# A change to a kernel

A Trainium2 kernel in Tile for eight cores. Each change is traced through the code before it is run; then its result is given, and at the end why.

## The inputs

From the reference program:

~~~python
D_MODEL = 1024
BATCH = 1
SEQ = 256
DEPTH = 2
GRID_W = 64
NA_HEADS = 8
NA_HEAD_DIM = 64
NA_WIDTH = NA_HEADS * NA_HEAD_DIM
NA_KH_MAX = 8
NA_KW = 16
FN_GROUPS = 8
FN_GROUP_DIM = 64
FN_WIDTH = FN_GROUPS * FN_GROUP_DIM
LRU_BLOCKS = 8
LRU_BLOCK_DIM = 64
LRU_WIDTH = LRU_BLOCKS * LRU_BLOCK_DIM
LRU_C = 8.0
CONV_W = 4
CONV_PAD_LEFT = 2
N_BRANCH = 3
BRANCH_WIDTH = 512
SPLITS = [NA_WIDTH, 2 * NA_WIDTH, 3 * NA_WIDTH, 3 * NA_WIDTH + FN_WIDTH,
          3 * NA_WIDTH + FN_WIDTH + LRU_WIDTH, 3 * NA_WIDTH + FN_WIDTH + 2 * LRU_WIDTH]
IN_COLS = 3 * NA_WIDTH + FN_WIDTH + 2 * LRU_WIDTH + N_BRANCH * D_MODEL
D_FF = 3 * D_MODEL
N_EXPERTS = 8
TOP_K = 2
D_FF_EXPERT = D_FF // TOP_K
N_DENSE = (DEPTH + 1) // 2
N_MOE = DEPTH // 2
RMS_EPS = 1e-6
kernel_name = 'hybrid_na_fnet_rglru_moe_encoder'
_drawn_inputs = setup_float32
def setup_float32(seed: int = 0) -> dict:
    key = jax.random.key(0)
    ks = jax.random.split(key, 24)
    f32 = jnp.float32
    def nrm(kk, shape, scale):
        return jax.random.normal(kk, shape, f32) * scale
    a_c = jax.random.uniform(ks[11], (DEPTH, 2, LRU_WIDTH), f32, 0.9, 0.999)
    a_base = a_c ** (1.0 / LRU_C)
    lru_lambda = jnp.log(a_base) - jnp.log1p(-a_base)
    return {
        'x': nrm(ks[0], (BATCH, SEQ, D_MODEL), 1.0),
        'norm_mix_g': 1.0 + nrm(ks[1], (DEPTH, D_MODEL), 0.02),
        'w_in': nrm(ks[2], (DEPTH, D_MODEL, IN_COLS), D_MODEL ** -0.5),
        'b_in': nrm(ks[3], (DEPTH, IN_COLS), 0.02),
        'na_rpb': nrm(ks[4], (DEPTH, NA_HEADS, 2 * NA_KH_MAX - 1, 2 * NA_KW - 1), 0.02),
        'conv_w': nrm(ks[5], (DEPTH, CONV_W, LRU_WIDTH), CONV_W ** -0.5),
        'conv_b': nrm(ks[6], (DEPTH, LRU_WIDTH), 0.02),
        'lru_wa': nrm(ks[7], (DEPTH, 2, LRU_BLOCKS, LRU_BLOCK_DIM, LRU_BLOCK_DIM), LRU_BLOCK_DIM ** -0.5),
        'lru_ba': nrm(ks[8], (DEPTH, 2, LRU_WIDTH), 0.02),
        'lru_wx': nrm(ks[9], (DEPTH, 2, LRU_BLOCKS, LRU_BLOCK_DIM, LRU_BLOCK_DIM), LRU_BLOCK_DIM ** -0.5),
        'lru_bx': nrm(ks[10], (DEPTH, 2, LRU_WIDTH), 0.02),
        'lru_lambda': lru_lambda,
        'w_branch': nrm(ks[12], (DEPTH, N_BRANCH, BRANCH_WIDTH, D_MODEL), BRANCH_WIDTH ** -0.5),
        'w_out': nrm(ks[13], (DEPTH, D_MODEL, D_MODEL), D_MODEL ** -0.5),
        'norm_ffn_g': 1.0 + nrm(ks[14], (DEPTH, D_MODEL), 0.02),
        'ffn_w_gu': nrm(ks[15], (N_DENSE, D_MODEL, 2 * D_FF), D_MODEL ** -0.5),
        'ffn_w_down': nrm(ks[16], (N_DENSE, D_FF, D_MODEL), D_FF ** -0.5),
        'router_w': nrm(ks[17], (N_MOE, D_MODEL, N_EXPERTS), D_MODEL ** -0.5),
        'moe_w_gu': nrm(ks[18], (N_MOE, N_EXPERTS, D_MODEL, 2 * D_FF_EXPERT), D_MODEL ** -0.5),
        'moe_w_down': nrm(ks[19], (N_MOE, N_EXPERTS, D_FF_EXPERT, D_MODEL), D_FF_EXPERT ** -0.5),
        'final_g': 1.0 + nrm(ks[20], (D_MODEL,), 0.02),
    }
def setup_float32(seed=0):
    import zlib
    import numpy as np
    out = dict(_drawn_inputs(seed))
    spreads = {}
    factors = {'na_rpb': 14.599, 'lru_ba': 26.001, 'lru_bx': 7.631, 'final_g': 8.692}
    for name, (base, spread) in spreads.items():
        noise = np.random.default_rng([zlib.crc32(name.encode()), seed]).standard_normal(out[name].shape)
        drawn = base * np.exp(spread * noise) if base else spread * noise
        out[name] = __import__('jax').numpy.asarray(drawn.astype(out[name].dtype))
    for name, factor in factors.items():
        out[name] = (out[name] * factor).astype(out[name].dtype)
    return out
def setup_inputs():
    return {k: jnp.asarray(v).astype(jnp.bfloat16) for k, v in setup_float32(0).items()}
~~~

## The kernel

This version passes the check below. Parts that the changes do not touch are left out, as marked.

~~~python
import contextlib
import numpy as np
import concourse.bass as bass
from concourse import mybir
BF = mybir.dt.bfloat16
F16 = mybir.dt.float16
F32 = mybir.dt.float32
ALU = mybir.AluOpType
AF = mybir.ActivationFunctionType
RG = [list(range(8))]
ALL = ("core_a", "core_b", "hbm")
CAP = 96
def input_shard_spec():
    return {
        "na_rpb": (None, ALL, None, None),
        "conv_w": (None, None, ALL),
        "conv_b": (None, ALL),
        "lru_wa": (None, None, ALL, None, None),
        "lru_wx": (None, None, ALL, None, None),
        "lru_ba": (None, None, ALL),
        "lru_bx": (None, None, ALL),
# ... lines 22 to 28 stand in the diff
def _tables():
    s = np.arange(256)
    d = np.arange(64)
    cs = np.cos(2 * np.pi * np.outer(s, s) / 256) / 16
    ss = -np.sin(2 * np.pi * np.outer(s, s) / 256) / 16
    cd = np.cos(2 * np.pi * np.outer(d, d) / 64) / 8
    sd = np.sin(2 * np.pi * np.outer(d, d) / 64) / 8
    t = {}
    seq = np.stack([cs, ss], 0).reshape(2, 2, 128, 256)
    t["seq"] = seq.transpose(2, 0, 1, 3).reshape(128, 1024).astype(np.float16)
    cds = np.concatenate([cd, sd], 1)
    p = np.arange(128)
    lt = (p[:, None] < p[None, :]).astype(np.float16)
    t["id"] = np.eye(128, dtype=np.float16)
# ... lines 43 to 51 left out
    t["c16"] = np.concatenate([lt, np.concatenate([cds, cds], 0), ii, sumsel.reshape(128, 64), flip], 1).astype(np.float16)
    g = (p[:, None] % 32 == p[None, :] % 32).astype(np.float32)
    t["c32"] = np.concatenate([np.broadcast_to(np.arange(288), (128, 288)), g], 1).astype(np.float32)
# ... lines 55 to 57 left out
    msk = np.where(ok, 0.0, -1e30).astype(np.float32)
    t["mask"] = np.concatenate([msk, msk], 0)
    oh = np.zeros((8, 128, 16), np.float32)
    for r in range(8):
        oh[r, :, r] = 1
        oh[r, :, 8 + r] = 1
    t["oh"] = oh
    return t
def kernel(tc, ins, outs):
    nc = tc.nc
    out = outs[0]
    T = _tables()
    dr = {k: nc.inline_tensor(v, name="tbl_" + k) for k, v in T.items()}
    pid = nc.partition_id()
    with contextlib.ExitStack() as es:
# ... lines 73 to 79 stand in the diff
            return ap.tile(shape, dt, name=name, tag=tag or name, bufs=bufs)
        def PS(shape=(128, 512), dt=F32):
            return pp.tile(list(shape), dt, name="bank", tag="bank")
        sy, sc, ve, po, pe = nc.sync, nc.scalar, nc.vector, nc.gpsimd, nc.tensor
        def after(dma, inst):
# ... lines 85 to 94 stand in the diff
        wg = [W([128, 8, 3, 128], BF, f"wg{l}") for l in range(2)]
        wb, wo = {}, {}
# ... lines 97 to 148 stand in the diff
        bgr = W([128, 2, 3], BF, "bgr")
        for l in range(2):
# ... lines 151 to 171 stand in the diff
        ve.memset(ones32[:], 1.0)
        half = W([128, 2], F32, "half")
        ve.memset(half[:], -0.5)
        identb = W([128, 128], BF, "identb")
        ve.tensor_copy(identb[:], ident[:])
        gnf = W([128, 8], F32, "gnf")
        ve.tensor_copy(gnf[:], gn[:, 0, :])
        uxp = S([128, 259], F16, "uxp")
        def bcast(*jobs):
            with tc.collective(replica_groups=RG, shared_outs=[j[0] for j in jobs], sems=len(jobs)) as cc:
                incs = []
                for i, (dst, src, pattern, sizes, form) in enumerate(jobs):
                    incs.append(cc.remote_dma_broadcast_einops(dst, src, remote_sem=cc.sems[i], sizes=sizes, **{form: pattern}))
                for i, j in enumerate(jobs):
                    cc.wait_inc(cc.sems[i], incs[i], acquire=[j[0]])
        def r_cols(ssum):
            ms = S([128, 2], F32, "ms")
            ve.tensor_scalar(ms[:], ssum, 1.0 / 1024, 1e-6, ALU.mult, ALU.add)
            rc = S([128, 2], F32, "rc")
            po.tensor_tensor(rc[:], ms[:], half[:], ALU.pow)
            return ms, rc
        def r_row(ms, rc, want_rms):
            dr_ = S([128, 2, 128], F32, "dr")
            for h in range(2):
                ve.tensor_scalar(dr_[:, h, :], ident[:], rc[:, h:h + 1], None, ALU.mult)
            pr = PS()
            pe.matmul(pr[:, 0:256], ones32[:], dr_[:].rearrange("p a b -> p (a b)"), start=True, stop=True)
            r = S([128, 256], F32, "r")
            sc.activation(r[:], pr[:, 0:256], AF.Copy)
            if not want_rms:
                return r, None
            rm_ = S([128, 2], F32, "rmsc")
            ve.tensor_tensor(rm_[:], ms[:], rc[:], ALU.mult)
            dm = S([128, 2, 128], F16, "dm")
            for h in range(2):
                ve.tensor_scalar(dm[:, h, :], ident[:], rm_[:, h:h + 1], None, ALU.mult)
            return r, dm
        def residual(pd, hown, hg, hgs, extra=None):
            x16 = S([128, 256], F16, "x16", bufs=2)
            ve.scalar_tensor_tensor(x16[:], pd, hgs, hg[:], ALU.mult, ALU.add)
            hn = S([128, 256], F32, "hown", bufs=2)
            ve.scalar_tensor_tensor(hn[:], pd, 0.5, hown[:], ALU.mult, ALU.add)
            sq = S([128, 256], BF, "sqo")
            sc.activation(sq[:], hn[:], AF.Square)
            pss = PS()
            for h in range(2):
                pe.matmul(pss[:, h:h + 1], sq[:, h * 128:h * 128 + 128], ones[:, 0:1], start=True, stop=True)
            sso = S([128, 2], F32, "sso")
            ve.tensor_copy(sso[:], pss[:, 0:2])
            xg = S([128, 8, 256], F16, "xg", bufs=2)
# ... lines 222 to 246 stand in the diff
            pc = PS()
            for t in range(4):
# ... lines 249 to 260 stand in the diff
            sc.activation(th[:], tr[:], AF.Tanh, scale=sp4[:, l:l + 1], bias=sp4[:, l:l + 1])
            a2 = S([128, 256], F32, "a2")
            ve.tensor_tensor(a2[:], a[:], a[:], ALU.mult)
# ... lines 264 to 277 stand in the diff
            pS = PS((128, 2, 256))
            for qt in range(2):
                pe.matmul(pS[:, qt, :], qf[0:64, qt * 128:qt * 128 + 128], kg[0:64, :], start=True, stop=True)
            sm = S([128, 2, 256], F32, "sm")
            mx = S([128, 2], F32, "mx")
            for qt in range(2):
                j = 2 - 2 * qt
                ve.tensor_tensor_reduce(sm[:, qt, :], pS[:, qt, :], bias8[:, l, j:j + 4, :].rearrange("p a b -> p (a b)"), 1.0, -3e38, ALU.add, ALU.max, mx[:, qt:qt + 1])
            nm = S([128, 2], F32, "nm")
            ve.tensor_scalar(nm[:], mx[:], -0.125, None, ALU.mult)
            pr_ = S([128, 2, 256], F16, "pr_")
# ... lines 289 to 294 stand in the diff
            po.tensor_scalar(u2[64:128], u2[64:128], 0.044715, 1.0, ALU.mult, ALU.add)
# ... lines 296 to 381 stand in the diff
                s = b * 4 + s4
                for h in range(2):
                    pe.transpose(px[:, s4, h * 128:h * 128 + 128], xt[:, h, s:1024:8], identb[:])
            for s4 in range(4):
                s = b * 4 + s4
                if s4 % 2:
                    sc.activation(xg[:, s, :], px[:, s4, :], AF.Copy, scale=gnf[:, s:s + 1])
                else:
                    ve.tensor_scalar(xg[:, s, :], px[:, s4, :], gnf[:, s:s + 1], None, ALU.mult)
        cwf = W([128, 2, 4], F32, "cwf")
        po.tensor_copy(cwf[:], cw[:])
        cbf = W([128, 2], F32, "cbf")
        po.tensor_copy(cbf[:], cb[:])
        dg = W([128, 2, 4, 128], F16, "dg")
        def make_dg(l, e):
            for t in range(4):
                e.tensor_scalar(dg[0:64, l, t, :], ident[0:64], cwf[0:64, l, t:t + 1], None, ALU.mult)
                e.tensor_scalar(dg[64:128, l, t, :], ident[64:128], cwf[64:128, l, 3 - t:4 - t], None, ALU.mult)
        ve.tensor_copy(wa[0][:, :, 1, :], wa[0][:, :, 0, :])
        make_dg(0, ve)
        po.memset(uxp[:], 0.0)
        bd = W([128, 2, 2, 128], BF, "bd")
        po.memset(bd[:], 0.0)
        for a in range(2):
            po.tensor_copy(bd[a * 64:a * 64 + 64, :, :, a * 64:a * 64 + 64], braw[a * 64:a * 64 + 64])
        lbh = W([128, 3, 2], F32, "lbh")
        po.tensor_scalar(lbh[:], lrp[:], 0.5, None, ALU.mult)
        bgh = W([128, 2, 3], F32, "bgh")
        lf = W([128, 2], F32, "lf")
        po.tensor_copy(lf[:], lrp[:, 0, :])
        neg = W([128, 2], F32, "neg")
        po.tensor_scalar(neg[:], lf[:], -1.0, None, ALU.mult)
# ... lines 414 to 418 left out
        ve.tensor_scalar(den[:], ew[:], 2.0, None, ALU.add)
        ve.reciprocal(den[:], den[:])
# ... lines 421 to 425 left out
        ve.tensor_scalar(poly[:], s2[:], 1.0 / 15, 1.0 / 13, ALU.mult, ALU.add)
        for cc in (11, 9, 7, 5, 3, 1):
            ve.tensor_tensor(poly[:], poly[:], s2[:], ALU.mult)
            ve.tensor_scalar(poly[:], poly[:], 1.0 / cc, None, ALU.add)
# ... lines 430 to 432 left out
        ve.scalar_tensor_tensor(sp4[:], poly[:], 8.0, sp4[:], ALU.mult, ALU.add)
        nsp4 = W([128, 2], F32, "nsp4")
        ve.tensor_scalar(nsp4[:], sp4[:], -1.0, None, ALU.mult)
        brep = W([128, 2, 7, 64], BF, "brep")
        bias8 = W([128, 2, 6, 64], F32, "bias8")
        def prep_layer(l):
            pb = PS()
            for nm, pl in PLACE + [("ux", 1)]:
                pe.matmul(pb[:, pl * 64:pl * 64 + 64], ones[0:1, :], brow[0:1, l, SEG[nm], :], start=True, stop=True)
            sc.activation(brep[:, l].rearrange("p a b -> p (a b)"), pb[:, 0:448], AF.Copy)
            prb = PS((128, 8, 64))
            pe.matmul(prb[:, 0:6, :].rearrange("p a b -> p (a b)"), flip, rb[:, l].rearrange("p a b -> p (a b)"), start=True, stop=True)
            ve.scalar_tensor_tensor(bias8[:, l], prb[:, 0:6, :], 8.0, msk[:].rearrange("p (o c) -> p o c", o=1).to_broadcast([128, 6, 64]), ALU.mult, ALU.add)
        prep_layer(0)
        hown = S([128, 256], F32, "hown", bufs=2)
        px = PS((128, 4, 256), BF)
        for h in range(2):
            pe.transpose(px[:, 0, h * 128:h * 128 + 128], xo[:, h, :], identb[:])
        ve.tensor_copy(hown[:], px[:, 0, :])
        gow = W([128, 2, 2], F32, "gow")
        po.tensor_copy(gow[:], gor[:])
        goh = W([128, 2, 2], F32, "goh")
        po.tensor_scalar(goh[:], gor[:], 0.5, None, ALU.mult)
        po.tensor_scalar(bgh[:], bgr[:], 0.5, None, ALU.mult)
        def make_hg(hown, j, l):
            hg = S([128, 256], F32, "hg")
# ... lines 459 to 534 stand in the diff
        for h in range(2):
            pt = PS((128, 8, 128), F16)
            for s in range(8):
                pe.transpose(pt[:, s, :], xg[:, s, h * 128:h * 128 + 128], ident[:])
            sc.activation(xtok[:, h], pt[:], AF.Copy)
        m8 = S([128, 2, 8], F32, "m8")
        for h in range(2):
            ve.max(m8[:, h, :], lg[:, h, :])
        lo = S([128, 2, 8], F32, "lo")
        ve.tensor_tensor(lo[:], lg[:], oh[:], ALU.mult)
        own = S([128, 2], F32, "own")
        ve.tensor_reduce(own[:], lo[:], axis=mybir.AxisListType.X, op=ALU.add)
        mk = S([128, 2], F16, "mk")
        ve.tensor_tensor(mk[:], own[:], m8[:, :, 1], ALU.is_ge)
        ppos = PS()
        pe.matmul(ppos[:, 0:1], lt, mk[:, 0:1], start=True, stop=True)
        pe.matmul(ppos[:, 1:2], lt, mk[:, 1:2], start=True, stop=False)
        pe.matmul(ppos[:, 1:2], ones[:], mk[:, 0:1], start=False, stop=True)
        pe.matmul(ppos[:, 2:3], ones[:], mk[:, 0:1], start=True, stop=False)
        pe.matmul(ppos[:, 2:3], ones[:], mk[:, 1:2], start=False, stop=True)
# ... lines 555 to 559 left out
        ve.tensor_tensor(rm[:], rc[:], mk[:], ALU.mult)
        d = S([128, 2], F32, "d")
        def combine():
# ... lines 563 to 565 left out
            ve.tensor_tensor(d[:], d[:], rc[:], ALU.mult)
            sc.activation(d[:], d[:], AF.Tanh, scale=0.5)
            ve.tensor_scalar(d[:], d[:], 0.25, 0.25, ALU.mult, ALU.add)
            ve.tensor_tensor(d[:], d[:], mk[:], ALU.mult)
        def gather(c0):
            pg = S([128, 2, CAP], F16, "pg")
            for h in range(2):
                ve.tensor_scalar(pg[:, h, :], iota[:, c0:c0 + CAP], pos[:, h:h + 1], rm[:, h:h + 1], ALU.is_equal, ALU.mult)
            xsel = S([128, 8, CAP], F16, "xsel")
            for b in range(2):
                pxs = PS((128, 4, 128))
                for s4 in range(4):
                    s = 4 * b + s4
                    for h in range(2):
                        pe.matmul(pxs[:, s4, 0:CAP], xtok[:, h, s, :], pg[:, h, :], start=(h == 0), stop=(h == 1))
                if b:
                    sc.activation(xsel[:, 4:8, :], pxs[:, :, 0:CAP], AF.Copy)
# ... lines 583 to 585 left out
        def scatter_matrix(c0):
            pcw = S([128, 2, CAP], F16, "pcw")
            ppc = PS((128, 1024), F16)
            for h in range(2):
                ve.tensor_scalar(pcw[:, h, :], iota[:, c0:c0 + CAP], pos[:, h:h + 1], d[:, h:h + 1], ALU.is_equal, ALU.mult)
                pe.transpose(ppc[0:CAP, h * 128:h * 128 + 128], pcw[:, h, :], ident[:])
# ... lines 592 to 594 left out
        def expert_up(xsel):
            ae = S([128, 12, CAP], F16, "ae")
            for m in range(6):
                pm = PS((128, 4, 128))
                for j in range(4):
                    col = (j // 2) * 1536 + m * 256 + (j % 2) * 128
                    for s in range(8):
                        pe.matmul(pm[:, j, 0:CAP], mgu[:, s, col:col + 128], xsel[:, s, :], start=(s == 0), stop=(s == 7))
                t = S([128, 2, CAP], F16, "te", bufs=2)
                sc.activation(t[:], pm[:, 0:2, 0:CAP], AF.Tanh, scale=0.5)
                g2 = S([128, 2, CAP], F16, "g2", bufs=2)
                ve.scalar_tensor_tensor(g2[:], t[:], 1.0, pm[:, 0:2, 0:CAP], ALU.add, ALU.mult)
                ve.tensor_tensor(ae[:, 2 * m:2 * m + 2, :], g2[:], pm[:, 2:4, 0:CAP], ALU.mult)
            return ae
        def expert_down(ae, pct, e, put):
            ye = S([128, 512], F16, "ye", bufs=2)
            py = PS()
            for i in range(12):
                pe.matmul(py[0:CAP, :], ae[:, i, :], mdn[i][:, e * 512:e * 512 + 512], start=(i == 0), stop=(i == 11))
            sc.activation(ye[0:CAP, 0:256], py[0:CAP, 0:256], AF.Copy)
            ve.tensor_copy(ye[0:CAP, 256:512], py[0:CAP, 256:512])
            for h in range(2):
                pq = PS()
# ... lines 618 to 623 left out
        po.tensor_copy(h16[:], hown[:])
        hres = S([128, 8, 32], F16, "hres")
        bcast((hres[:], h16[:], "R p (S m) -> S p R m", {"m": 32}, "rearrange"))
        ae = expert_up(xsel)
        parts = [S([128, 2, 512], F16, f"part{e}", tag=f"pa{e}") for e in range(2)]
        rcm = S([128, 2, 2, 512], F16, "rcm", tag="rcv")
        def put_copy(e, h, pq):
            if h:
                sc.activation(parts[e][:, h, :], pq[:], AF.Copy)
            else:
                ve.tensor_copy(parts[e][:, h, :], pq[:])
        pz = PS()
        for e in range(2):
            expert_down(ae, pct, e, put_copy)
            bcast((rcm[:, e], parts[e][:], "R (S p) h d -> S (R p) h d", None, "rearrange"))
        for g in range(4):
            for q in range(2):
                pe.matmul(pz[g * 32:g * 32 + 32, q * 128:q * 128 + 128], hres[:, 2 * g + q, :], ident[:], start=(q == 0), stop=False, tile_position=(0, g * 32))
# ... lines 642 to 646 left out
        pn = PS()
        pe.matmul(pn[:, 0:1], grp, zs[:], start=True, stop=True)
        zr = S([128, 1], F32, "zr")
        ve.tensor_scalar(zr[:], pn[:, 0:1], 1.0 / 1024, 1e-6, ALU.mult, ALU.add)
        po.tensor_tensor(zr[:], zr[:], half[:, 0:1], ALU.pow)
        fin = S([128, 256], BF, "fin")
        ve.scalar_tensor_tensor(fin[:], pz[:, 0:256], zr[:], fg[:], ALU.mult, ALU.mult)
        fall = S([128, 8, 256], BF, "fall", tag="mall")
        bcast((fall[:], fin[:], "R p f -> S p R f", None, "repeat"))
        ov = out[0].rearrange("(r m) (g f) -> g m r f", r=8, g=4)
        for g in range(4):
            e = sy if g % 2 else sc
            e.dma_start(out=ov[g], in_=fall[g * 32:g * 32 + 32])
~~~

## The check

Each version is built for the chip and then run in the instruction-level simulator with its race detector on. The run must end, and the outputs must be finite and agree with the reference within bounds. A version can fail by a data race, a semaphore race, a deadlock, NaN or inf, wrong values, a read of memory that it has not written, or a refusal by the build. The simulator fills memory that was never written with NaN and refuses most reads of bytes that still belong to an earlier tile. Tile gives a tile its slot at its first write; tiles of one tag take their slots in the order in which the code first writes them, while other ready work may be reordered; a deadlock over slots is found when the kernel is built.

## Change 1, to the kernel above

~~~diff
--- before.py
+++ after.py
@@ -22,7 +22,7 @@
         "lru_lambda": (None, None, ALL),
         "w_branch": (None, None, None, ALL),
         "w_out": (None, None, ALL),
-        "ffn_w_down": (None, ALL, None),
+        "ffn_w_down": (None, None, ALL),
         "moe_w_gu": (None, ALL, None, None),
         "moe_w_down": (None, ALL, None, None),
     }
@@ -73,7 +73,8 @@
         es.enter_context(nc.allow_non_contiguous_dma(reason="small parameter loads"))
         wp = es.enter_context(tc.sbuf_pool(name="wp", bufs=1))
         ap = es.enter_context(tc.sbuf_pool(name="ap", bufs=1))
-        pp = es.enter_context(tc.psum_pool(name="pp", bufs=8))
+        pp = es.enter_context(tc.psum_pool(name="pp", bufs=7))
+        pw = es.enter_context(tc.psum_pool(name="pw", bufs=1))
         def W(shape, dt, name, tag=None):
             return wp.tile(shape, dt, name=name, tag=tag or name)
         def S(shape, dt, name, bufs=1, tag=None):
@@ -85,10 +86,10 @@
             tc.add_manual_dep(dma.ins, inst.ins.name,
                               mybir.DependencyInfo(mybir.DependencyClass.Sync, mybir.DependencyReason.DATA))
         ident = W([128, 128], F16, "ident")
+        xt = S([128, 2, 1024], BF, "xt", tag="rcv")
+        for h in range(2):
+            sy.dma_start(out=xt[:, h], in_=ins["x"][0, h * 128:h * 128 + 128, :])
         sc.dma_start(out=ident[:], in_=dr["id"][:, :])
-        xt = S([128, 2, 1024], BF, "xt", tag="rcv")
-        for h in range(2):
-            sy.dma_start(out=xt[:, h], in_=ins["x"][0, h * 128:h * 128 + 128, :])
         gn = W([128, 2, 8], BF, "gn")
         sc.dma_start(out=gn[:], in_=ins["norm_mix_g"].rearrange("l (p s) -> p l s", s=8))
         wa = [W([128, 8, 7, 64], BF, f"wa{l}") for l in range(2)]
@@ -97,52 +98,54 @@
         SEG = {"q": 0, "k": 1, "v": 2, "uf": 3, "ux": 4, "ug": 5}
         PLACE = [("ux", 0), ("q", 2), ("uf", 3), ("k", 4), ("ug", 5), ("v", 6)]
         win = [ins["w_in"][l].rearrange("(p s) c -> p s c", s=8) for l in range(2)]
-        def load_wa(l, names):
-            return [sy.dma_start(out=wa[l][:, :, pl, :], in_=win[l][:, :, bass.ds(pid * 64 + SEG[nm] * 512, 64)])
-                    for nm, pl in PLACE if nm in names]
-        def load_wg(l):
-            return [sy.dma_start(out=wg[l][:, :, k, :], in_=win[l][:, :, bass.ds(pid * 128 + 3072 + k * 1024, 128)])
-                    for k in range(3)]
-        def load_mix(l):
+        def load_wa(l, nm):
+            pl = dict(PLACE)[nm]
+            return sy.dma_start(out=wa[l][:, :, pl, :], in_=win[l][:, :, bass.ds(pid * 64 + SEG[nm] * 512, 64)])
+        def load_wg(l, k):
+            return sy.dma_start(out=wg[l][:, :, k, :], in_=win[l][:, :, bass.ds(pid * 128 + 3072 + k * 1024, 128)])
+        def load_wb(l):
             wb[l] = W([128, 3, 4, 128], BF, f"wb{l}", tag="wb")
+            return sy.dma_start(out=wb[l][:], in_=ins["w_branch"][l].rearrange("k (p s) c -> p k s c", s=4))
+        def load_wo(l):
             wo[l] = W([128, 8, 128], BF, f"wo{l}", tag="wo")
-            return [sy.dma_start(out=wb[l][:], in_=ins["w_branch"][l].rearrange("k (p s) c -> p k s c", s=4)),
-                    sy.dma_start(out=wo[l][:], in_=ins["w_out"][l].rearrange("(p s) c -> p s c", s=8))]
-        load_wa(0, ("ux",))
-        brow = W([1, 2, 6, 64], BF, "brow")
-        for l in range(2):
-            sc.dma_start(out=brow[:, l], in_=ins["b_in"][l:l + 1, 0:3072].rearrange("o (g r) -> o g r", g=6)[:, :, bass.ds(pid * 64, 64)])
+            return sy.dma_start(out=wo[l][:], in_=ins["w_out"][l].rearrange("(p s) c -> p s c", s=8))
         cw = W([128, 2, 4], BF, "cw")
         cb = W([128, 2], BF, "cb")
         for h in range(2):
-            sc.dma_start(out=cw[h * 64:h * 64 + 64], in_=ins["conv_w"].rearrange("l t d -> d l t"))
-            sc.dma_start(out=cb[h * 64:h * 64 + 64], in_=ins["conv_b"].rearrange("l d -> d l"))
-        load_wa(0, ("q", "uf"))
+            po.dma_start(out=cw[h * 64:h * 64 + 64], in_=ins["conv_w"].rearrange("l t d -> d l t"))
         braw = W([128, 2, 2, 64], BF, "braw")
         for j, nm in enumerate(("lru_wa", "lru_wx")):
-            sc.dma_start(out=braw[:, j], in_=ins[nm].rearrange("l a o c d -> (a o c) l d"))
+            po.dma_start(out=braw[:, j], in_=ins[nm].rearrange("l a o c d -> (a o c) l d"))
         lrp = W([128, 3, 2], BF, "lrp")
         for j, nm in enumerate(("lru_lambda", "lru_ba", "lru_bx")):
-            sc.dma_start(out=lrp[:, j, :], in_=ins[nm].rearrange("l a d -> (a d) l"))
-        load_wa(0, ("k", "ug", "v"))
+            po.dma_start(out=lrp[:, j, :], in_=ins[nm].rearrange("l a d -> (a d) l"))
+        for h in range(2):
+            po.dma_start(out=cb[h * 64:h * 64 + 64], in_=ins["conv_b"].rearrange("l d -> d l"))
+        brow = W([1, 2, 6, 64], BF, "brow")
+        load_wa(0, "ux")
+        sy.dma_start(out=brow[:, 0], in_=ins["b_in"][0:1, 0:3072].rearrange("o (g r) -> o g r", g=6)[:, :, bass.ds(pid * 64, 64)])
+        for nm in ("q", "uf", "k", "ug", "v"):
+            load_wa(0, nm)
         c16 = W([128, 576], F16, "c16")
-        sc.dma_start(out=c16[:], in_=dr["c16"][:, :])
+        sy.dma_start(out=c16[:], in_=dr["c16"][:, :])
         lt, cds, ii, sumsel, flip = (c16[:, 0:128], c16[:, 128:256], c16[:, 256:384].rearrange("p (h m) -> p h m", h=2),
                                      c16[:, 384:448].rearrange("p (h m) -> p h m", h=2), c16[:, 448:576])
         msk = W([128, 64], F32, "msk")
-        sc.dma_start(out=msk[:], in_=dr["mask"][:, :])
+        sy.dma_start(out=msk[:], in_=dr["mask"][:, :])
         rb = W([128, 2, 6, 64], BF, "rb")
         rpt = ins["na_rpb"][0, 0, :, :].tensor
-        for l in range(2):
-            for h in range(2):
-                src = bass.AP(rpt, l * 465 + (5 - h) * 31 - 48, [[1, 64], [31, 6], [1, 64]])
-                sc.dma_start(out=rb[h * 64:h * 64 + 64, l], in_=src)
+        def load_rb(l):
+            return [sy.dma_start(out=rb[h * 64:h * 64 + 64, l], in_=bass.AP(rpt, l * 465 + (5 - h) * 31 - 48, [[1, 64], [31, 6], [1, 64]]))
+                    for h in range(2)]
+        load_rb(0)
+        for k in range(3):
+            load_wg(0, k)
+        seq = W([128, 2, 2, 256], F16, "seq")
+        sy.dma_start(out=seq[:].rearrange("p a b c -> p (a b c)"), in_=dr["seq"][:, :])
+        load_wb(0)
         xo = W([128, 2, 128], BF, "xo")
         sy.dma_start(out=xo[:], in_=ins["x"][0].rearrange("(h p) d -> p h d", p=128)[:, :, bass.ds(pid * 128, 128)])
-        load_wg(0)
-        seq = W([128, 2, 2, 256], F16, "seq")
-        sy.dma_start(out=seq[:].rearrange("p a b c -> p (a b c)"), in_=dr["seq"][:, :])
-        load_mix(0)
+        load_wo(0)
         gor = W([128, 2, 2], BF, "gor")
         for j, nm in enumerate(("norm_ffn_g", "norm_mix_g")):
             sy.dma_start(out=gor[:, j, :], in_=ins[nm].rearrange("l (k q) -> q l k", q=128)[:, :, bass.ds(pid, 1)].rearrange("q l k -> q (l k)"))
@@ -151,21 +154,46 @@
             sy.dma_start(out=bgr[:, l, :], in_=ins["b_in"][l, bass.ds(pid * 128 + 3072, 2176)].rearrange("(k q) -> q k", q=128)[:, 0:17:8])
         fgu = W([128, 8, 2, 384], BF, "fgu")
         v = ins["ffn_w_gu"][0].rearrange("(p s) c -> p s c", s=8)
-        for j in range(2):
-            for hf in range(2):
+        for hf in range(2):
+            for j in range(2):
                 sy.dma_start(out=fgu[:, 4 * hf:4 * hf + 4, j, :], in_=v[:, 4 * hf:4 * hf + 4, bass.ds(pid * 384 + j * 3072, 384)])
-        fdn = W([128, 3, 1024], BF, "fdn")
-        for i in range(3):
-            sy.dma_start(out=fdn[:, i], in_=ins["ffn_w_down"][0, i * 128:i * 128 + 128, :])
+        fdn = W([128, 8, 3, 128], BF, "fdn")
+        sy.dma_start(out=fdn[:, 0:4], in_=ins["ffn_w_down"][0].rearrange("(r p i) c -> p r i c", r=8, i=3)[:, 0:4])
+        sy.dma_start(out=fdn[:, 4:8], in_=ins["ffn_w_down"][0].rearrange("(r p i) c -> p r i c", r=8, i=3)[:, 4:8])
         mgu = W([128, 8, 3072], BF, "mgu")
         mgv = ins["moe_w_gu"][0, 0].rearrange("(p s) c -> p s c", s=8)
-        def load_mgu(m, q):
-            res = []
-            for b in (0, 1536):
-                o = b + m * 256
-                res.append(sy.dma_start(out=mgu[:, q * 4:q * 4 + 4, o:o + 256], in_=mgv[:, q * 4:q * 4 + 4, o:o + 256]))
-            return res
         mdv = ins["moe_w_down"][0, 0].rearrange("(i p) c -> p i c", p=128)
+        c32 = W([128, 416], F32, "c32")
+        iota, grp = c32[:, 0:288], c32[:, 288:416]
+        oh = W([128, 2, 8], F32, "oh")
+        rw = W([128, 8, 8], BF, "rw")
+        fg = W([128, 256], BF, "fg")
+        def mgu_load(m, q, b):
+            o = b * 1536 + m * 256
+            return lambda: sy.dma_start(out=mgu[:, q * 4:q * 4 + 4, o:o + 256], in_=mgv[:, q * 4:q * 4 + 4, o:o + 256])
+        late = [lambda nm=nm: load_wa(1, nm) for nm in ("ux", "q", "uf", "k", "ug", "v")]
+        late += [lambda: sy.dma_start(out=brow[:, 1], in_=ins["b_in"][1:2, 0:3072].rearrange("o (g r) -> o g r", g=6)[:, :, bass.ds(pid * 64, 64)])]
+        late += [lambda h=h: sy.dma_start(out=rb[h * 64:h * 64 + 64, 1], in_=bass.AP(rpt, 465 + (5 - h) * 31 - 48, [[1, 64], [31, 6], [1, 64]])) for h in range(2)]
+        late += [lambda k=k: load_wg(1, k) for k in range(3)]
+        late += [lambda: load_wb(1), lambda: load_wo(1)]
+        late += [lambda: sy.dma_start(out=c32[:], in_=dr["c32"][:, :]),
+                 lambda: sy.dma_start(out=oh[:].rearrange("p a b -> p (a b)"), in_=dr["oh"][bass.ds(pid, 1)].rearrange("o p e -> (o p) e")),
+                 lambda: sy.dma_start(out=rw[:], in_=ins["router_w"][0].rearrange("(p s) e -> p s e", s=8))]
+        late += [lambda g=g: sy.dma_start(out=fg[g * 32:g * 32 + 32, :], in_=ins["final_g"][g * 256:g * 256 + 256].rearrange("(o c) -> o c", o=1).to_broadcast([32, 256])) for g in range(4)]
+        late += [mgu_load(m, q, b) for m in range(6) for q in range(2) for b in range(2)]
+        mdn = []
+        def mdn_load(i):
+            def go():
+                if i == 0:
+                    t = [W([128, 6, 1024], BF, "mdna", tag="fgu"), W([128, 3, 1024], BF, "mdnb", tag="fdn"), W([128, 3, 1024], BF, "mdnc", tag="wg0")]
+                    mdn.extend([t[0][:, i] for i in range(6)] + [t[1][:, i] for i in range(3)] + [t[2][:, i] for i in range(3)])
+                return sy.dma_start(out=mdn[i], in_=mdv[:, i, :])
+            return go
+        late += [mdn_load(i) for i in range(12)]
+        def release(n, inst):
+            for _ in range(n):
+                if late:
+                    after(late.pop(0)(), inst)
         ones = W([128, 128], BF, "ones")
         ve.memset(ones[:], 1.0)
         ones32 = W([128, 128], F32, "ones32")
@@ -222,25 +250,31 @@
             ssa = S([128, 8, 2], F32, "ssa")
             bcast((xg[:], x16[:], "R (d s) f -> S (R d) s f", {"s": 8}, "repeat"),
                   (ssa[:], sso[:], "R p f -> S p R f", None, "repeat"))
+            fill(x16[:], 16)
             ssum = S([128, 2], F32, "ssum")
             ve.tensor_reduce(ssum[:], ssa[:].rearrange("p r h -> p h r"), axis=mybir.AxisListType.X, op=ALU.add)
             return xg, ssum, hn
-        def mixer(l, xg, ssum, hown, hg, hgs):
+        scrap = pw.tile([128, 512], F32, name="scrap")
+        def fill(src, n, w=256):
+            for _ in range(n):
+                pe.matmul(scrap[:, 0:w], ident[0:src.shape[0], :], src, start=True, stop=True)
+        def mixer(l, xg, ssum, hown, hg, hgs, n1, n2, n3):
             w = wa[l]
             ms, rc = r_cols(ssum)
+            firsts = []
             def proj(c0):
                 ps = PS()
                 for s in range(8):
                     lh = w[:, s, c0:c0 + 2, :].rearrange("p a b -> p (a b)")
-                    pe.matmul(ps[:, 0:256], lh, xg[:, s, :], start=(s == 0), stop=False)
+                    firsts.append(pe.matmul(ps[:, 0:256], lh, xg[:, s, :], start=(s == 0), stop=False))
                 return ps
             def close(ps, c0):
                 lh = brep[:, l, c0:c0 + 2, :].rearrange("p a b -> p (a b)")
                 for h in range(2):
                     pe.matmul(ps[:, h * 128:h * 128 + 128], lh, dm[:, h, :], start=False, stop=(h == 1))
+            r, dm = r_row(ms, rc, True)
             p3 = proj(0)
-            p1 = proj(2)
-            r, dm = r_row(ms, rc, True)
+            release(n1, firsts[0])
             close(p3, 0)
             ve.tensor_tensor(uxp[0:64, 2:258], p3[0:64, 0:256], r[0:64], ALU.mult)
             ve.tensor_tensor(uxp[64:128, 256:0:-1], p3[64:128, 0:256], r[64:128], ALU.mult)
@@ -249,12 +283,11 @@
                 pe.matmul(pc[:, 0:256], dg[:, l, t, :], uxp[:, t:t + 256], start=(t == 0), stop=(t == 3))
             c = S([128, 256], F16, "c")
             ve.tensor_scalar(c[:], pc[:, 0:256], cbf[:, l:l + 1], None, ALU.add)
-            pr = PS()
-            pe.matmul(pr[:, 0:256], bd[:, 0, l, :], c[:], start=True, stop=True)
-            pi = PS()
-            pe.matmul(pi[:, 0:256], bd[:, 1, l, :], c[:], start=True, stop=True)
+            pr = PS((128, 2, 256))
+            for j in range(2):
+                pe.matmul(pr[:, j, :], bd[:, j, l, :], c[:], start=True, stop=True)
             tr = S([128, 256], F32, "tr")
-            sc.activation(tr[:], pr[:, 0:256], AF.Tanh, scale=0.5, bias=lbh[:, 1, l:l + 1])
+            sc.activation(tr[:], pr[:, 0, :], AF.Tanh, scale=0.5, bias=lbh[:, 1, l:l + 1])
             a = S([128, 256], F32, "a")
             sc.activation(a[:], tr[:], AF.Exp, scale=nsp4[:, l:l + 1], bias=nsp4[:, l:l + 1])
             th = S([128, 256], F32, "th")
@@ -264,14 +297,11 @@
             om = S([128, 256], F32, "om")
             ve.scalar_tensor_tensor(om[:], a2[:], 1.0, th[:], ALU.add, ALU.mult)
             ve.memset(om[:, 0:1], 1.0)
-            ti = S([128, 256], F32, "ti")
-            sc.activation(ti[:], pi[:, 0:256], AF.Tanh, scale=0.5, bias=lbh[:, 2, l:l + 1])
-            ic = S([128, 256], F32, "ic")
-            ve.scalar_tensor_tensor(ic[:], ti[:], 1.0, c[:], ALU.add, ALU.mult)
-            p2 = proj(4)
+            p1 = proj(2)
             close(p1, 2)
             qf = S([128, 256], F16, "qf")
             ve.tensor_tensor(qf[:], p1[:, 0:256], r[:], ALU.mult)
+            p2 = proj(4)
             close(p2, 4)
             kg = S([128, 256], F16, "kg")
             ve.tensor_tensor(kg[:], p2[:, 0:256], r[:], ALU.mult)
@@ -289,6 +319,51 @@
             sums = S([128, 2], F32, "sums")
             for qt in range(2):
                 sc.activation(pr_[:, qt, :], sm[:, qt, :], AF.Exp, scale=0.125, bias=nm[:, qt:qt + 1], accum_out=sums[:, qt:qt + 1])
+            ti = S([128, 256], F32, "ti")
+            sc.activation(ti[:], pr[:, 1, :], AF.Tanh, scale=0.5, bias=lbh[:, 2, l:l + 1])
+            ic = S([128, 256], F32, "ic")
+            ve.scalar_tensor_tensor(ic[:], ti[:], 1.0, c[:], ALU.add, ALU.mult)
+            mul = S([128, 256], F32, "mul")
+            sc.activation(mul[:], om[:], AF.Sqrt, scale=0.25)
+            bt = S([128, 256], F32, "bt")
+            ve.tensor_tensor(bt[:], mul[:], ic[:], ALU.mult)
+            hs = S([128, 256], F16, "hs")
+            ve.tensor_tensor_scan(hs[:], a[:], bt[:], 0.0, ALU.mult, ALU.add)
+            ve.reciprocal(sums[:], sums[:])
+            p16 = S([128, 2, 256], F16, "p16")
+            for qt in range(2):
+                ve.tensor_scalar(p16[:, qt, :], pr_[:, qt, :], sums[:, qt:qt + 1], None, ALU.mult)
+            pv = PS((128, 2, 256))
+            for h in range(2):
+                for s in range(8):
+                    pe.matmul(pv[:, h, 0:64], xg[:, s, h * 128:h * 128 + 128], w[:, s, 6, :], start=(s == 0), stop=False)
+                pe.matmul(pv[:, h, 0:64], dm[:, h, :], brep[:, l, 6, :], start=False, stop=True)
+            vt = S([128, 2, 64], F16, "vt")
+            for h in range(2):
+                sc.activation(vt[:, h, :], pv[:, h, 0:64], AF.Copy, scale=rc[:, h:h + 1])
+            pT = PS((128, 2, 256), F16)
+            for qt in range(2):
+                for kt in range(2):
+                    pe.transpose(pT[:, kt, qt * 128:qt * 128 + 128], p16[:, qt, kt * 128:kt * 128 + 128], ident[:])
+            pTs = S([128, 2, 256], F16, "pTs")
+            ve.tensor_copy(pTs[:], pT[:])
+            yab = S([64, 2, 256], F16, "yab")
+            py = PS()
+            for kt in range(2):
+                pe.matmul(py[0:64, 0:256], vt[:, kt, :], pTs[:, kt, :], start=(kt == 0), stop=(kt == 1))
+            ve.tensor_copy(yab[:, 0, :], py[0:64, 0:256])
+            pA = PS((128, 2, 256))
+            for h in range(2):
+                pe.matmul(pA[:, h, 0:128], qf[64:128, h * 128:h * 128 + 128], cds[64:128, :], start=True, stop=True)
+            fa = S([128, 2, 128], F16, "fa")
+            sc.activation(fa[:], pA[:, :, 0:128], AF.Copy)
+            pB = PS()
+            n = 0
+            for h in range(2):
+                for j in range(2):
+                    pe.matmul(pB[0:64, 0:256], fa[:, h, j * 64:j * 64 + 64], seq[:, j, h, :], start=(n == 0), stop=(n == 3))
+                    n += 1
+            sc.activation(yab[:, 1, :], pB[0:64, 0:256], AF.Copy)
             u = kg[64:128, :]
             u2 = S([128, 256], F32, "u2")
             po.tensor_tensor(u2[64:128], u, u, ALU.mult)
@@ -296,86 +371,52 @@
             po.tensor_tensor(u2[64:128], u2[64:128], u, ALU.mult)
             tg = S([128, 256], F32, "tg")
             sc.activation(tg[64:128], u2[64:128], AF.Tanh, scale=0.7978845608028654)
-            mul = S([128, 256], F32, "mul")
-            sc.activation(mul[:], om[:], AF.Sqrt, scale=0.25)
-            bt = S([128, 256], F32, "bt")
-            ve.tensor_tensor(bt[:], mul[:], ic[:], ALU.mult)
-            hs = S([128, 256], F16, "hs")
-            ve.tensor_tensor_scan(hs[:], a[:], bt[:], 0.0, ALU.mult, ALU.add)
+            gl = S([128, 256], F32, "gl")
+            ve.scalar_tensor_tensor(gl[64:128], tg[64:128], 1.0, u, ALU.add, ALU.mult)
+            gs = S([128, 3, 256], F32, "gs")
+            for k in range(3):
+                pg = PS()
+                for s in range(8):
+                    pe.matmul(pg[:, 0:256], wg[l][:, s, k, :], xg[:, s, :], start=(s == 0), stop=(s == 7))
+                ve.tensor_tensor(gs[:, k, :], pg[:, 0:256], r[:], ALU.mult)
             pH = PS()
             pe.matmul(pH[64:128, 0:256], ii[:, 0, :], hs[:], start=True, stop=False)
             pe.matmul(pH[64:128, 0:256], ii[:, 1, :], hs[:, ::-1], start=False, stop=True)
-            gl = S([128, 256], F32, "gl")
-            ve.scalar_tensor_tensor(gl[64:128], tg[64:128], 1.0, u, ALU.add, ALU.mult)
             yc = S([128, 256], F16, "yc")
             ve.tensor_tensor(yc[64:128], pH[64:128, 0:256], gl[64:128], ALU.mult)
-            pv = PS((128, 2, 256))
-            for h in range(2):
-                for s in range(8):
-                    pe.matmul(pv[:, h, 0:64], xg[:, s, h * 128:h * 128 + 128], w[:, s, 6, :], start=(s == 0), stop=False)
-                pe.matmul(pv[:, h, 0:64], dm[:, h, :], brep[:, l, 6, :], start=False, stop=True)
-            vt = S([128, 2, 64], F16, "vt")
-            for h in range(2):
-                sc.activation(vt[:, h, :], pv[:, h, 0:64], AF.Copy, scale=rc[:, h:h + 1])
-            pA = PS((128, 2, 256))
-            for h in range(2):
-                pe.matmul(pA[:, h, 0:128], qf[64:128, h * 128:h * 128 + 128], cds[64:128, :], start=True, stop=True)
-            fa = S([128, 2, 128], F16, "fa")
-            sc.activation(fa[:], pA[:, :, 0:128], AF.Copy)
-            pB = PS()
-            n = 0
-            for h in range(2):
-                for j in range(2):
-                    pe.matmul(pB[0:64, 0:256], fa[:, h, j * 64:j * 64 + 64], seq[:, j, h, :], start=(n == 0), stop=(n == 3))
-                    n += 1
-            yab = S([64, 2, 256], F16, "yab")
-            sc.activation(yab[:, 1, :], pB[0:64, 0:256], AF.Copy)
-            ve.reciprocal(sums[:], sums[:])
-            p16 = S([128, 2, 256], F16, "p16")
-            for qt in range(2):
-                ve.tensor_scalar(p16[:, qt, :], pr_[:, qt, :], sums[:, qt:qt + 1], None, ALU.mult)
-            pT = PS((128, 2, 256), F16)
-            for qt in range(2):
-                for kt in range(2):
-                    pe.transpose(pT[:, kt, qt * 128:qt * 128 + 128], p16[:, qt, kt * 128:kt * 128 + 128], ident[:])
-            pTs = S([128, 2, 256], F16, "pTs")
-            ve.tensor_copy(pTs[:], pT[:])
-            py = PS()
-            for kt in range(2):
-                pe.matmul(py[0:64, 0:256], vt[:, kt, :], pTs[:, kt, :], start=(kt == 0), stop=(kt == 1))
-            ve.tensor_copy(yab[:, 0, :], py[0:64, 0:256])
             yAB = S([128, 4, 2, 256], F16, "yAB")
             yC = S([128, 4, 256], F16, "yC")
             bcast((yAB[:], yab[:], "R (d s) b f -> S (R d) s b f", {"s": 4}, "repeat"),
                   (yC[:], yc[64:128], "R (d s) f -> S (R d) s f", {"s": 4}, "repeat"))
             gt = S([128, 3, 256], F16, "gt")
             for k in range(3):
-                pg = PS()
-                for s in range(8):
-                    pe.matmul(pg[:, 0:256], wg[l][:, s, k, :], xg[:, s, :], start=(s == 0), stop=(s == 7))
-                gs = S([128, 256], F32, "gs", bufs=2)
-                ve.tensor_tensor(gs[:], pg[:, 0:256], r[:], ALU.mult)
-                sc.activation(gt[:, k, :], gs[:], AF.Tanh, scale=0.5, bias=bgh[:, l, k:k + 1])
+                sc.activation(gt[:, k, :], gs[:, k, :], AF.Tanh, scale=0.5, bias=bgh[:, l, k:k + 1])
+            fill(yab[:, 0, :], 16)
             m = S([128, 3, 256], F16, "m")
             for k in range(3):
                 pk = PS()
                 for s in range(4):
                     rhs = yC[:, s, :] if k == 2 else yAB[:, s, k, :]
-                    pe.matmul(pk[:, 0:256], wb[l][:, k, s, :], rhs, start=(s == 0), stop=(s == 3))
+                    im = pe.matmul(pk[:, 0:256], wb[l][:, k, s, :], rhs, start=(s == 0), stop=(s == 3))
                 ve.scalar_tensor_tensor(m[:, k, :], gt[:, k, :], 1.0, pk[:, 0:256], ALU.add, ALU.mult)
                 if k:
                     ve.tensor_tensor(m[:, 0, :], m[:, 0, :], m[:, k, :], ALU.add)
+            release(n2, im)
             mall = S([128, 8, 256], F16, "mall")
             bcast((mall[:], m[:, 0, :], "R (d s) f -> S (R d) s f", {"s": 8}, "repeat"))
+            fill(m[:, 0, :], 16)
             pd = PS()
             for s in range(8):
-                pe.matmul(pd[:, 0:256], wo[l][:, s, :], mall[:, s, :], start=(s == 0), stop=(s == 7))
+                im = pe.matmul(pd[:, 0:256], wo[l][:, s, :], mall[:, s, :], start=(s == 0), stop=(s == 7))
+            release(n3, im)
             return residual(pd[:, 0:256], hown, hg, hgs)
         ssum = S([128, 2], F32, "ssum")
         sqj = S([128, 1024], BF, "sqj", tag="part")
         for h in range(2):
             sc.activation(sqj[:], xt[:, h, :], AF.Square, accum_out=ssum[:, h:h + 1])
         xg = S([128, 8, 256], F16, "xg", bufs=2)
+        for _ in range(24):
+            pe.matmul(scrap[:, 0:128], ones[:], ones[:], start=True, stop=True)
         for b in range(2):
             px = PS((128, 4, 256), BF)
             for s4 in range(4):
@@ -459,76 +500,49 @@
             po.tensor_scalar(hg[:], hown[:], gow[:, j, l:l + 1], None, ALU.mult)
             return hg, goh[:, j, l:l + 1]
         hg, hgs = make_hg(hown, 0, 0)
-        xg, ssum, hown = mixer(0, xg, ssum[:], hown, hg, hgs)
+        xg, ssum, hown = mixer(0, xg, ssum[:], hown, hg, hgs, 0, 2, 2)
         ms, rc = r_cols(ssum[:])
-        act = S([128, 3, 256], F16, "act")
-        r = None
+        r, _ = r_row(ms, rc, False)
+        acts = []
+        jobs = []
         for i in range(3):
             pgu = PS((128, 2, 256))
             for j in range(2):
                 for s in range(8):
-                    first = pe.matmul(pgu[:, j, :], fgu[:, s, j, i * 128:i * 128 + 128], xg[:, s, :], start=(s == 0), stop=(s == 7))
+                    im = pe.matmul(pgu[:, j, :], fgu[:, s, j, i:384:3], xg[:, s, :], start=(s == 0), stop=(s == 7))
                     if i == 0 and j == 0 and s == 0:
-                        g_ffn = first
-            if r is None:
-                r, _ = r_row(ms, rc, False)
+                        release(10, im)
             gu = S([128, 2, 256], F16, "gu", bufs=2)
             ve.tensor_tensor(gu[:], pgu[:], r[:].rearrange("p (o c) -> p o c", o=1).to_broadcast([128, 2, 256]), ALU.mult)
             tg = S([128, 256], F16, "tgf", bufs=2)
             sc.activation(tg[:], gu[:, 0, :], AF.Tanh, scale=0.5)
             gg = S([128, 256], F16, "gg", bufs=2)
             ve.scalar_tensor_tensor(gg[:], tg[:], 1.0, gu[:, 0, :], ALU.add, ALU.mult)
-            ve.tensor_tensor(act[:, i, :], gg[:], gu[:, 1, :], ALU.mult)
-        for d_ in load_wa(1, ("ux", "q", "uf", "k", "ug", "v")) + load_wg(1) + load_mix(1):
-            after(d_, g_ffn)
+            act = S([128, 256], F16, f"act{i}")
+            ve.tensor_tensor(act[:], gg[:], gu[:, 1, :], ALU.mult)
+            aall = S([128, 8, 256], F16, f"aall{i}", tag=("part", "rcv", "mall")[i])
+            acts.append(aall)
+            jobs.append((aall[:], act[:], "R p f -> S p R f", None, "repeat"))
+        bcast(*jobs)
+        fill(act[:], 16)
         hg, hgs = make_hg(hown, 1, 1)
         make_dg(1, po)
+        prep_layer(1)
         po.tensor_copy(wa[1][:, :, 1, :], wa[1][:, :, 0, :])
-        prep_layer(1)
-        part = S([128, 8, 256], F16, "part")
-        for j2 in range(4):
-            pdn = PS((128, 2, 256))
-            for jj in range(2):
-                j = 2 * j2 + jj
-                for i in range(3):
-                    pe.matmul(pdn[:, jj, :], fdn[:, i, j * 128:j * 128 + 128], act[:, i, :], start=(i == 0), stop=(i == 2))
-            if j2 % 2:
-                sc.activation(part[:, 2 * j2:2 * j2 + 2, :], pdn[:], AF.Copy)
-            else:
-                ve.tensor_copy(part[:, 2 * j2:2 * j2 + 2, :], pdn[:])
-        rcv = S([128, 8, 256], F16, "rcv")
-        bcast((rcv[:], part[:], "R p S f -> S p R f", None, "rearrange"))
         pd = PS()
-        for s in range(8):
-            pe.matmul(pd[:, 0:256], ident[:], rcv[:, s, :], start=(s == 0), stop=(s == 7))
+        for i in range(3):
+            for s in range(8):
+                im = pe.matmul(pd[:, 0:256], fdn[:, s, i, :], acts[i][:, s, :], start=(i == 0 and s == 0), stop=(i == 2 and s == 7))
+        release(2, im)
         xg, ssum, hown = residual(pd[:, 0:256], hown, hg, hgs)
-        for m in range(6):
-            for q in range(2):
-                for d_ in load_mgu(m, q):
-                    after(d_, g_ffn)
-        mdn = [W([128, 6, 1024], BF, "mdna", tag="fgu"), W([128, 3, 1024], BF, "mdnb", tag="fdn"), W([128, 3, 1024], BF, "mdnc", tag="wg0")]
-        mdn = [mdn[0][:, i] for i in range(6)] + [mdn[1][:, i] for i in range(3)] + [mdn[2][:, i] for i in range(3)]
-        for i in range(12):
-            after(sy.dma_start(out=mdn[i], in_=mdv[:, i, :]), g_ffn)
-        c32 = W([128, 416], F32, "c32")
-        iota, grp = c32[:, 0:288], c32[:, 288:416]
-        oh = W([128, 2, 8], F32, "oh")
-        rw = W([128, 8, 8], BF, "rw")
-        fg = W([128, 256], BF, "fg")
-        dl = [sc.dma_start(out=c32[:], in_=dr["c32"][:, :]),
-              sc.dma_start(out=oh[:].rearrange("p a b -> p (a b)"), in_=dr["oh"][bass.ds(pid, 1)].rearrange("o p e -> (o p) e")),
-              sc.dma_start(out=rw[:], in_=ins["router_w"][0].rearrange("(p s) e -> p s e", s=8))]
-        for g in range(4):
-            dl.append(sc.dma_start(out=fg[g * 32:g * 32 + 32, :], in_=ins["final_g"][g * 256:g * 256 + 256].rearrange("(o c) -> o c", o=1).to_broadcast([32, 256])))
-        for d_ in dl:
-            after(d_, g_ffn)
         hg, hgs = make_hg(hown, 0, 1)
-        xg, ssum, hown = mixer(1, xg, ssum[:], hown, hg, hgs)
+        xg, ssum, hown = mixer(1, xg, ssum[:], hown, hg, hgs, 14, 2, 2)
         ms, rc = r_cols(ssum[:])
         pl = PS((128, 2, 256))
         for h in range(2):
             for s in range(8):
-                pe.matmul(pl[:, h, 0:8], xg[:, s, h * 128:h * 128 + 128], rw[:, s, :], start=(s == 0), stop=(s == 7))
+                im = pe.matmul(pl[:, h, 0:8], xg[:, s, h * 128:h * 128 + 128], rw[:, s, :], start=(s == 0), stop=(s == 7))
+        release(99, im)
         lg = S([128, 2, 8], F32, "lg")
         ve.tensor_copy(lg[:], pl[:, :, 0:8])
         xtok = S([128, 2, 8, 128], F16, "xtok", tag="yAB")
~~~

### Trace

1. Hunks in order.
- `ffn_w_down` becomes sharded on its last axis.
- PSUM pool `pp` drops from 8 to 7 banks; a pool `pw` with 1 bank is added.
- `xt` is loaded before `ident`.
- The loaders are split per tile. `cw`, `braw`, `lrp` and `cb` move to the `po` queue, and `c16`, `msk`, `rb` and half of `brow` to `sy`.
- `fdn` becomes `[128, 8, 3, 128]`. A list `late` of deferred DMAs appears, with `release(n, inst)`.
- `scrap` and `fill` add dummy matmuls.
- `mixer` takes n1..n3 and is reordered; `pr` and `pi` share one tile, and `gs` becomes `[128,3,256]`.
- Warm-up matmuls precede the first transposes.
- The FFN broadcasts activations (`act0..2` into `aall0..2`, tags part/rcv/mall) instead of partial sums.
- The late loads of layer 1 and MoE weights now come from `release`.

2. Down-projection indexing. Is the row order of `fdn` the order of the activations? The source is `"(r p i) c -> p r i c", r=8, i=3`, and 3072/24 gives p=128. So `fdn[p,r,i,:]` is row 384r+3p+i. Core r computes gate and up columns with `fgu[:, s, j, i:384:3]`, column 3p+i of its 384 (offset pid*384). The counts are 128 for i=0 (0..381), i=1 (1..382) and i=2 (2..383). `acts[i][p, r, :]` comes from core r through `"R p f -> S p R f"`. The accumulation over i and s then covers every row once: 24 matmuls, start at i=0,s=0, stop at i=2,s=7. The output has the 128 columns of this core's shard, as `w_out` gives, and `hgs` and the factor 0.5 in `residual` still absorb the tanh's factor 2. The sums agree.

3. Strided stationary operand: step 3 with 128 columns lies inside the range the TensorE page gives even for fast weight load. Legal.

4. Tags and sizes. `aall0` is 8*256*2 = 4096 B in tag part, whose other user `sqj` (2048 B) is last read or written at the start. `aall1` takes rcv from `xt`, which the initial transposes finish with, and `rcm` (4096 B) takes it much later. `aall2` takes mall after layer 0's `wo` matmuls, and layer 1's `mall` follows the FFN matmuls that read `acts[2]`. Can a remote write land before a peer's old readers finish? Each destination is in `shared_outs` and acquired through its own `cc.sems[i]`; the three jobs make `sems=len(jobs)` = 3, with indices 0..2. Each source tile is distinct, so `act1` does not overwrite `act0` during its send.

5. Count of `late`: 6 `wa1`, 1 `brow`, 2 `rb`, 3 `wg1`, `wb1`, `wo1` = 14; `c32`, `oh`, `rw` = 17; 4 `fg` = 21; 24 `mgu` = 45; 12 `mdn` = 57.
- Mixer 0 releases 0+2+2: ux, q, uf, k.
- FFN releases 10: ug, v, brow1, rb1 twice, wg1 three times, wb1, wo1. The total is 14.
- `prep_layer(1)` reads `brow[...,1,...]` and `rb[:,1]` after that, and `wa[1]` is copied after its ux load. `wb[1]` exists before `wb[l]` is read in mixer 1.
- After the down matmuls 2 go: `c32`, `oh`. Mixer 1 releases 14: `rw`, 4 `fg`, 9 `mgu`. Then 2+2 `mgu`, leaving 11 `mgu` + 12 `mdn`, taken by `release(99)`.
`rw` is therefore loaded in code order before the router matmuls, and `iota`, `grp` before `gather`. No read precedes its writer.

6. Do the `wb`, `wo`, fgu, fdn, wg0 reuses cut off a reader? `wb1` and `wo1` are written after the layer 0 matmuls in code. `mdn_load(0)` runs after all FFN and mixer 0 reads. Sizes: 12288 against 6*1024*2 = 12288, and 6144 against 6144 twice. The comprehension's `i` is local to it, so `out=mdn[i]` keeps the argument of `mdn_load`.

7. Manual dependencies: `after(late.pop(0)(), inst)` creates the DMA after `inst`, and the dependency runs from DMA to a matmul already traced. Can `sy` block itself? Every such matmul needs only loads placed earlier in code: the first of mixer 1 needs `wa1` and `xg`, both older. The graph stays acyclic.

8. PSUM with seven slots. In mixer the open tiles at worst are `pr` (held until `ti` reads `pr[:,1,:]`), `p1`, `p2`, `pS`, then `pv`, `pT`, `py`. Question: does a slot wait on something later? `pr` is last read by the `ti` activation, which needs only matmuls already issued and stands before `pv`. `p1`, `p2` and `pS` need only DVE reads whose inputs exist. Three `pg` tiles are each emptied by one `ve.tensor_tensor` into `gs[:, k, :]`. In the tail `pz` is first written after the `expert_down` tiles and holds one slot. No cycle over seven slots.

9. Shared gate bank: `pr[:, j, :]` is two complete one-matmul groups, 512 fp32 = 2 KiB. The second `start=True` clears bits, not data, per the Trainium skill's PSUM page, and nothing accumulates on the first afterwards. ACT's reads follow both writes in code, and bank-level dependencies order them, so no collision with the PE. `pv` likewise closes its h=0 group before h=1 opens.

10. `scrap`: one private bank, written by TensorE only, never read. Its sources: `x16` (128 partitions), `yab[:, 0, :]` (64, with `ident[0:64, :]`), `m[:, 0, :]` and `act[:]`, all F16 like `ident` and all written before. For `yab` slot 0 the copy from `py` stands earlier. The broadcasts read the same tiles, so read beside read. The warm-up uses `ones`, memset before. `residual` names `fill` before its definition textually, but is called only from later code.

11. Reordered mixer lines. `dm`, `r` come from `r_row` before `close(p3, 0)`. `om` precedes `mul`; `ic` precedes `bt`; `hs` precedes `pH`; `qf` precedes `pA`; `kg` precedes `u2`. `gl` is made before `yc`, and both inputs of `gl` start at partition 64. `bgh` and `gt` follow `gs`. Each name has its writer ahead.

12. Queues: `po.dma_start` carries plain bf16 copies into bf16 tiles, and no transpose is asked, so GpSimd is allowed. The `fdn` DMAs put p first on the SBUF side. SBUF growth is `gs`, 3072 against 2048 B; `act` stays 3*512 B. Small growth, no sum needed.

13. Weighing. No fault remains. The riskiest new access is the remote write of `aall0..2` into reused slots with three semaphores in one collective; `shared_outs=[j[0] for j in jobs]` with `acquire=[j[0]]` closes it. The next risk is seven PSUM slots, closed by step 8. Lines left out in the tail are untouched by the diff. The forecast is a pass.

Verdict before the run: it passes the check (chance of passing: 87 in 100).

### Result

The version passed the check.

## Why change 1 passed

A near version read memory that it had not written, or went out of bounds:

~~~text
concourse.bass_interp.WorkerFailure: Worker process crashed during simulation: 1 (exit code 1), 2 (exit code 1), 3 (exit code 1), 4 (exit code 1), 5 (exit code 1), 8 (exit code 1)
Worker 1 raised RuntimeError: Attempt to read data for sbuf tensor rw_180 (id: 32) accessed memory that's uninitialized
(The other workers' errors are in this exception's `raised`, and on stderr.)
~~~

From that version to this one:

~~~diff
--- before.py
+++ after.py
@@ -177,9 +177,9 @@
         late += [lambda k=k: load_wg(1, k) for k in range(3)]
         late += [lambda: load_wb(1), lambda: load_wo(1)]
-        late += [mgu_load(m, q, b) for m in range(6) for q in range(2) for b in range(2)]
         late += [lambda: sy.dma_start(out=c32[:], in_=dr["c32"][:, :]),
                  lambda: sy.dma_start(out=oh[:].rearrange("p a b -> p (a b)"), in_=dr["oh"][bass.ds(pid, 1)].rearrange("o p e -> (o p) e")),
                  lambda: sy.dma_start(out=rw[:], in_=ins["router_w"][0].rearrange("(p s) e -> p s e", s=8))]
         late += [lambda g=g: sy.dma_start(out=fg[g * 32:g * 32 + 32, :], in_=ins["final_g"][g * 256:g * 256 + 256].rearrange("(o c) -> o c", o=1).to_broadcast([32, 256])) for g in range(4)]
+        late += [mgu_load(m, q, b) for m in range(6) for q in range(2) for b in range(2)]
         mdn = []
         def mdn_load(i):
~~~

The easiest place to break was the position of `rw` in `late`. A deferred load exists only once `release` pops it, so code order decides whether it precedes its reader. Pops before the router matmuls are 0+2+2 in mixer 0, 10 in the FFN, 2 after the down-projection, then 14+2+2 in mixer 1: 34 in all. The rest come in `release(99, im)`, after those matmuls.

Here `rw` is entry 17: 14 layer-1 entries, then `c32`, `oh`, `rw`. The `release(n1, firsts[0])` call of mixer 1 pops it, so its DMA is traced before `pe.matmul(pl[:, h, 0:8], ..., rw[:, s, :], ...)`, and Tile orders that read after the write.

In the near version the 24 `mgu_load` entries stood ahead of `c32`, making `rw` entry 41. The 34 pops reached only 20 of the `mgu` entries, and `rw` was loaded by `release(99, im)` after its reader. The message names `rw_180` as uninitialized; the reader is likely that router matmul, the only printed read of `rw`. Moving the `mgu` line below `fg` is the only difference. The deciding rule comes from the code and the message: Tile by itself draws a read's dependency only to a write already traced.

On a chip. No chip run of this version is shown, and a pass in the simulator leaves that open.

The trace in hindsight. The forecast was right. Step 5 decided it: 57 entries and the order `rw`, 4 `fg`, 9 `mgu` in mixer 1's 14 recount correctly. Step 1 is false in "half of `brow` to `sy`": both halves go there, `brow[:, 1]` through `late`. Step 11 is false in "`bgh` and `gt` follow `gs`" as to `bgh`: `po.tensor_scalar(bgh[:], bgr[:], 0.5, None, ALU.mult)` is traced before `mixer` is first called, so only `gt` follows `gs`. In step 13, `acquire=[j[0]]` orders this core's later reads and writes, not a peer's old readers. Step 4's protection of those readers is left to `shared_outs`, whose working is not printed, so that part is a guess. The pass settles the doubt over `aall0..2` in the simulator only; the doubt over a deadlock on seven PSUM slots is settled by the build.

To carry over. When loads are moved into a list popped in counted batches, add up the pops made before each tile's first read and compare the sum with that load's position in the list.
